# A change to a kernel

A Trainium2 kernel in Tile for eight cores. Each change is traced through the code before it is run; then its result is given, and at the end why.

## The inputs

From the reference program:

~~~python
D_MODEL = 2048
BATCH = 1
SEQ = 256
DEPTH = 2
CHUNK = 64
N_EVEN = (DEPTH + 1) // 2
N_ODD = DEPTH // 2
D_A = D_MODEL // 2
A_HEADS = 8
A_HEAD_DIM = D_A // A_HEADS
CONV_W = 4
LRU_C = 8.0
D_B = D_MODEL // 2
B_GROUPS = 8
B_GROUP_DIM = D_B // B_GROUPS
B_BLOCK = 128
C_HEADS = 8
C_HEAD_DIM = (D_MODEL // 2) // C_HEADS
D_C = C_HEADS * C_HEAD_DIM
SB_QBLOCK = 128
D_D = D_MODEL // 2
POOL_WINDOWS = (2, 4, 8, 16)
D_GROUPS = len(POOL_WINDOWS)
D_GROUP_DIM = D_D // D_GROUPS
D_FF = -(-8 * D_MODEL // (3 * 256)) * 256
ALPHA = (2 * DEPTH) ** 0.25
BETA = (8 * DEPTH) ** -0.25
EPS = 1e-5
kernel_name = "hybrid_rglru_gmlp_stickbreak_pool_deepnorm"
_first_inputs = setup_float32
_narrow_inputs = setup_float32
~~~

The reference program's inputs, by name, type and shape, before any split over the cores:

~~~text
x: bfloat16 [1, 256, 2048]
c: bfloat16 [1, 2048]
ada_w: bfloat16 [2, 2048, 12288]
ada_b: bfloat16 [2, 12288]
norm_g: bfloat16 [2, 2, 2048]
norm_b: bfloat16 [2, 2, 2048]
ffn_w_gate: bfloat16 [2, 2048, 5632]
ffn_w_up: bfloat16 [2, 2048, 5632]
ffn_w_down: bfloat16 [2, 5632, 2048]
ab_w_in: bfloat16 [1, 2048, 4096]
ab_conv_w: bfloat16 [1, 4, 1024]
ab_conv_b: bfloat16 [1, 1024]
ab_w_r: bfloat16 [1, 8, 128, 128]
ab_b_r: bfloat16 [1, 8, 128]
ab_w_i: bfloat16 [1, 8, 128, 128]
ab_b_i: bfloat16 [1, 8, 128]
ab_lambda: bfloat16 [1, 1024]
ab_vnorm_g: bfloat16 [1, 1024]
ab_vnorm_b: bfloat16 [1, 1024]
ab_w_s: bfloat16 [1, 8, 128, 128]
ab_b_s: bfloat16 [1, 8, 128]
ab_w_out: bfloat16 [1, 2048, 2048]
cd_w_in: bfloat16 [1, 2048, 4096]
cd_w_pool: bfloat16 [1, 4, 256, 256]
cd_pool_scale: bfloat16 [1, 1024]
cd_w_out: bfloat16 [1, 2048, 2048]
~~~

## The kernel

This version passes the check below.

~~~python
from concourse import mybir
import concourse.bass as bass
from concourse.masks import make_identity
BF = mybir.dt.bfloat16
F32 = mybir.dt.float32
ACT = mybir.ActivationFunctionType
OP = mybir.AluOpType
AX = mybir.AxisListType
ALL = ("core_a", "core_b", "hbm")
G8 = [list(range(8))]
H_Y0, H_R0, H_A0, H_A1, H_R1, H_Y1, H_R2 = 11, 17, 57, 64, 67, 83, 93
ALPHA = 4 ** 0.25
EPS = 1e-5
def input_shard_spec():
    return {
        "ffn_w_gate": (None, None, ALL),
        "ffn_w_up": (None, None, ALL),
        "ffn_w_down": (None, ALL, None),
        "ab_w_in": (None, ALL, None),
        "ab_w_out": (None, None, ALL),
        "cd_w_out": (None, None, ALL),
        "ab_w_r": (None, ALL, None, None),
        "ab_w_i": (None, ALL, None, None),
        "ab_b_r": (None, ALL, None),
        "ab_b_i": (None, ALL, None),
        "ab_lambda": (None, ALL),
        "ab_conv_w": (None, None, ALL),
        "ab_conv_b": (None, ALL),
        "ab_vnorm_g": (None, ALL),
        "ab_vnorm_b": (None, ALL),
        "ab_w_s": (None, ALL, None, None),
        "ab_b_s": (None, ALL, None),
        "norm_g": (None, None, ALL),
        "norm_b": (None, None, ALL),
    }
R_VG, R_VB, R_BS = 0, 32, 64
R_ADA, R_NG, R_NB, R_PS, R_CW, R_BR, R_BI, R_LAM, R_CB = 1, 33, 41, 65, 73, 77, 78, 79, 80
def kernel(tc, ins, outs):
    nc = tc.nc
    pid = nc.partition_id()
    with (
        tc.sbuf_pool(name="const", bufs=1) as cp,
        tc.sbuf_pool(name="wts", bufs=1) as wp,
        tc.sbuf_pool(name="acts", bufs=1) as ap,
        tc.sbuf_pool(name="scr", bufs=2) as sp,
        tc.psum_pool(name="mm", bufs=6) as pm,
        tc.psum_pool(name="aux", bufs=2) as pa,
        tc.manual_schedule(engines={mybir.EngineType.SP, mybir.EngineType.PE, mybir.EngineType.DVE, mybir.EngineType.Activation}),
    ):
        body(tc, nc, pid, ins, outs[0], cp, wp, ap, sp, pm, pa)
def body(tc, nc, pid, ins, out, cp, wp, ap, sp, pm, pa):
    V, S, T, P, SY = nc.vector, nc.scalar, nc.tensor, nc.gpsimd, nc.sync
    def mm():
        return pm.tile([128, 512], F32, name="mm")
    def aux(dt=F32):
        return pa.tile([128, 512 if dt == F32 else 1024], dt, name="aux", tag="aux")
    hist = []
    small, held = [], []
    def load(dst, src):
        i = SY.dma_start(out=dst, in_=src)
        for d_, s_ in small[:2] if len(hist) > 1 else ():
            SY.dma_start(out=d_, in_=s_)
            small.pop(0)
        n = 1
        for d in dst.shape:
            n *= d
        keep = 8 if len(hist) <= 20 else 3 if n > 170000 else 4
        if len(hist) >= keep:
            tc.add_manual_dep(
                i.ins, hist[-keep].ins.name,
                mybir.DependencyInfo(mybir.DependencyClass.Sync, mybir.DependencyReason.DATA),
                reason="keep few loads in flight")
        if held:
            tc.add_manual_dep(
                i.ins, held.pop().ins.name,
                mybir.DependencyInfo(mybir.DependencyClass.Sync, mybir.DependencyReason.DATA),
                reason="let an exchange go first")
        hist.append(i)
    W = {}
    QORD = (3, 0, 1, 2)
    def load_ada(l, t):
        v = ins["ada_w"][l].rearrange("(p k) (t n) -> p k t n", p=128, t=6)
        W["ada", l, t] = ts = []
        for h in range(2):
            t_ = wp.tile([128, 8, 256], BF, name="ada", bufs=6)
            ts.append(t_)
            for j in range(2):
                load(t_[:, 4 * j:4 * j + 4, :], v[:, 8 * h + 4 * j:8 * h + 4 * j + 4, t, bass.ds(pid * 256, 256)])
                yield
    def load_wout(l, name):
        v = ins[name][0].rearrange("(k p) n -> p k n", p=128)
        W["wout", l] = ts = []
        for h in range(4):
            t_ = wp.tile([128, 4, 256], BF, name="wout", bufs=4)
            ts.append(t_)
            load(t_[:], v[:, 4 * h:4 * h + 4, :])
            yield
    def load_gu(l):
        W["gu", l] = res = []
        for a, (c0, n) in enumerate(((0, 384), (384, 320))):
            res.append([[], []])
            for c in range(4):
                for h, nm in enumerate(("ffn_w_gate", "ffn_w_up")):
                    t_ = wp.tile([128, 4, n], BF, name=f"gu{a}", bufs=8)
                    res[-1][h].append(t_)
                    load(t_[:], ins[nm][l].rearrange("(k p) n -> p k n", p=128)[:, 4 * c:4 * c + 4, c0:c0 + n])
                    yield
    wd5 = wp.tile([128, 2048], BF, name="wd5")
    def load_wd(l):
        W["wd", l] = ws = []
        for k in range(6):
            n = 128 if k < 5 else 64
            t_ = wp.tile([128, 2048], BF, name="wd", bufs=5) if k < 5 else wd5
            ws.append(t_)
            for h in range(2):
                load(t_[0:n, h * 1024:(h + 1) * 1024], ins["ffn_w_down"][l][k * 128:k * 128 + n, h * 1024:(h + 1) * 1024])
                yield
    def load_win0():
        W["win", 0] = t_ = wp.tile([128, 2, 4096], BF, name="win")
        v = ins["ab_w_in"][0].rearrange("(k p) n -> p k n", p=128)
        for q in QORD:
            for h in range(2):
                c0 = q * 1024 + h * 512
                load(t_[:, :, c0:c0 + 512], v[:, :, c0:c0 + 512])
                yield
    def load_win1():
        W["win", 1] = t_ = wp.tile([128, 16, 512], BF, name="win1", tag="win")
        v = ins["cd_w_in"][0].rearrange("(k p) (t n) -> p k t n", p=128, t=4)
        for q in (1, 0, 2, 3):
            for h in range(4):
                load(t_[:, 4 * h:4 * h + 4, q * 128:(q + 1) * 128], v[:, 4 * h:4 * h + 4, q, bass.ds(pid * 128, 128)])
                yield
    def load_wpool():
        W["wpool"] = t_ = ap.tile([128, 4, 2, 256], BF, name="wpool", tag="wp", bufs=1)
        load(t_[:], ins["cd_w_pool"][0].rearrange("g (a p) e -> p g a e", p=128))
        yield
    def weights():
        for t in range(2):
            yield from load_ada(0, t)
        yield from load_win0()
        yield from load_ada(0, 2)
        yield from load_wout(0, "ab_w_out")
        yield from load_ada(0, 3)
        yield from load_ada(0, 4)
        yield from load_gu(0)
        yield from load_ada(0, 5)
        yield from load_wd(0)
        for l, t in ((1, 0), (1, 1)):
            yield from load_ada(l, t)
        yield from load_win1()
        yield from load_wout(1, "cd_w_out")
        yield from load_wpool()
        for t in range(2, 5):
            yield from load_ada(1, t)
        yield from load_gu(1)
        yield from load_ada(1, 5)
        yield from load_wd(1)
    stream = weights()
    count = [0]
    def pump(upto, hold=None):
        while count[0] < upto:
            next(stream, None)
            count[0] += 1
        if hold is not None and count[0] == upto:
            held.append(hold)
    idf = cp.tile([128, 128], F32, name="idf")
    make_identity(nc, idf[:])
    cc16 = cp.tile([128, 16], BF, name="cc16")
    S.dma_start(out=cc16[:], in_=ins["c"][0].rearrange("(p k) -> p k", p=128))
    xo = cp.tile([128, 2, 256], BF, name="xo")
    S.dma_start(out=xo[:], in_=ins["x"][0].rearrange("(t p) d -> p t d", p=128)[:, :, bass.ds(pid * 256, 256)])
    lamc = cp.tile([128, 1], BF, name="lamc")
    S.dma_start(out=lamc[:], in_=ins["ab_lambda"].rearrange("a p -> p a"))
    rowsa = cp.tile([128, 128], BF, name="rowsa")
    V.memset(rowsa[:], 0.0)
    rows = cp.tile([128, 128], BF, name="rows")
    V.memset(rows[:], 0.0)
    adab = ins["ada_b"].rearrange("l (t r) -> (l t) r", t=6)
    for j in range(2):
        S.dma_start(out=rowsa[12 * j:12 * j + 12, :], in_=adab[:, bass.ds(pid * 256 + j * 128, 128)])
    wri = cp.tile([128, 2, 128], BF, name="wri")
    wsr = cp.tile([128, 128], BF, name="wsr")
    small.extend((
        (rows[R_VG:R_VG + 1, :], ins["ab_vnorm_g"][:, :]),
        (rows[R_VB:R_VB + 1, :], ins["ab_vnorm_b"][:, :]),
        (rows[R_BS:R_BS + 1, :], ins["ab_b_s"][0]),
        (rows[R_NG:R_NG + 8, :], ins["norm_g"].rearrange("a b (j n) -> (a b j) n", j=2)),
        (rows[R_NB:R_NB + 8, :], ins["norm_b"].rearrange("a b (j n) -> (a b j) n", j=2)),
        (rows[R_PS:R_PS + 8, :], ins["cd_pool_scale"].rearrange("a (e n) -> (a e) n", e=8)),
        (rows[R_CW:R_CW + 4, :], ins["ab_conv_w"][0]),
        (rows[R_BR:R_BR + 1, :], ins["ab_b_r"][0]),
        (rows[R_BI:R_BI + 1, :], ins["ab_b_i"][0]),
        (rows[R_CB:R_CB + 1, :], ins["ab_conv_b"][:, :]),
        (wri[:, 0, :], ins["ab_w_r"][0, 0]),
        (wri[:, 1, :], ins["ab_w_i"][0, 0]),
        (wsr[:], ins["ab_w_s"][0, 0]),
    ))
    for _ in range(5):
        d_, s_ = small.pop(0)
        S.dma_start(out=d_, in_=s_)
    pump(16)
    win0 = W["win", 0]
    zs = [wp.tile([128, 8, 256], BF, name="zs", tag="wd", bufs=5) for _ in range(4)]
    idb = cp.tile([128, 128], BF, name="idb")
    V.tensor_copy(out=idb[:], in_=idf[:])
    th = sp.tile([128, 16], F32, name="thc", bufs=1)
    S.activation(out=th[:], in_=cc16[:], func=ACT.Tanh, scale=0.5)
    V.tensor_scalar(out=th[:], in0=th[:], scalar1=0.5, scalar2=0.5, op0=OP.mult, op1=OP.add)
    csil = cp.tile([128, 16], BF, name="csil")
    V.tensor_tensor(out=csil[:], in0=th[:], in1=cc16[:], op=OP.mult)
    la = cp.tile([128, 1], F32, name="la")
    S.activation(out=la[:], in_=lamc[:], func=ACT.Softplus, scale=-1.0)
    onf = cp.tile([128, 128], F32, name="onf")
    V.memset(onf[:], 1.0)
    warm = cp.tile([128, 1], F32, name="warm")
    S.activation(out=warm[:], in_=onf[:, 0:1], func=ACT.Gelu_apprx_tanh)
    onb = cp.tile([128, 1], BF, name="onb")
    V.memset(onb[:], 1.0)
    nhalf = cp.tile([128, 2], F32, name="nhalf")
    V.memset(nhalf[:], -0.5)
    px = pm.tile([128, 1024], BF, name="px", tag="mm")
    for j in range(2):
        for t in range(2):
            T.transpose(px[:, j * 256 + t * 128: j * 256 + t * 128 + 128], xo[:, t, j * 128:(j + 1) * 128], idb[:])
    ax = ap.tile([128, 2, 256], F32, name="ax", bufs=1)
    V.tensor_scalar(out=ax[:].rearrange("p a b -> p (a b)"), in0=px[:, 0:512], scalar1=ALPHA, scalar2=None, op0=OP.mult)
    adav = cp.tile([128, 2, 6, 2], F32, name="adav")
    def ada(l, t, fill=0):
        aw = W["ada", l, t]
        pz = aux()
        r0 = 6 * l + t
        T.matmul(pz[:, 0:2], lhsT=rowsa[:], rhs=idb[:, r0:r0 + 13:12], start=True, stop=True)
        for k in range(16):
            for j in range(2):
                T.matmul(pz[:, j:j + 1], lhsT=aw[k // 8][:, k % 8, j * 128:(j + 1) * 128], rhs=csil[:, k:k + 1],
                         start=False, stop=True, skip_group_check=True)
            if k in (7, 11) and fill:
                warmup(fill)
        V.tensor_copy(out=adav[:, l, t, :], in_=pz[:, 0:2])
    def warmup(n):
        pt = aux()
        for _ in range(n):
            T.matmul(pt[:], lhsT=idb[:], rhs=con["cdg"][:].rearrange("p a b -> p (a b)"), start=True, stop=True)
    def ng(l, s):
        return con["vecs"][:, R_NG + 4 * l + 2 * s:R_NG + 4 * l + 2 * s + 2]
    def nb(l, s):
        return con["vecs"][:, R_NB + 4 * l + 2 * s:R_NB + 4 * l + 2 * s + 2]
    def make_G(l, s):
        la_, t0 = (l, 3) if s == 0 else (l + 1, 0)
        gv = cp.tile([128, 3, 2], F32, name=f"gv{l}{s}")
        V.scalar_tensor_tensor(out=gv[:, 0, :], in0=adav[:, la_, t0 + 1, :], scalar=1.0, in1=ng(l, s), op0=OP.add, op1=OP.mult)
        V.scalar_tensor_tensor(out=gv[:, 1, :], in0=adav[:, la_, t0 + 1, :], scalar=1.0, in1=nb(l, s), op0=OP.add, op1=OP.mult)
        V.tensor_tensor(out=gv[:, 1, :], in0=gv[:, 1, :], in1=adav[:, la_, t0, :], op=OP.add)
        V.tensor_scalar(out=gv[:, 2, :], in0=gv[:, 0, :], scalar1=-1.0, scalar2=None, op0=OP.mult)
        return gv
    def gate1p(l, t):
        g = cp.tile([128, 2], F32, name=f"g1p{l}{t}")
        V.tensor_scalar(out=g[:], in0=adav[:, l, t, :], scalar1=1.0, scalar2=None, op0=OP.add)
        return g
    con, res = {}, {}
    def consts1():
        pv = aux(BF)
        T.transpose(pv[:, 0:128], rows[:], idb[:])
        vecs = cp.tile([128, 128], F32, name="vecs")
        V.tensor_copy(out=vecs[:], in_=pv[:, 0:128])
        pbc = aux()
        for i, r in enumerate((R_VG, R_VB, R_BS)):
            T.matmul(pbc[:, i * 128:(i + 1) * 128], lhsT=idb[:, r:r + 1].broadcast_to([128, 128]), rhs=rows[:], start=True, stop=True)
        vgb = cp.tile([128, 2, 128], BF, name="vgb")
        V.tensor_copy(out=vgb[:].rearrange("p a b -> p (a b)"), in_=pbc[:, 0:256])
        bsb = cp.tile([128, 128], F32, name="bsb")
        V.tensor_copy(out=bsb[:], in_=pbc[:, 256:384])
        pw = aux(BF)
        T.transpose(pw[:, 0:128], wsr[:], idb[:])
        wst = cp.tile([128, 128], BF, name="wst")
        V.tensor_copy(out=wst[:], in_=pw[:, 0:128])
        V.memset(wst[64:128, 0:64], 0.0)
        con.update(vecs=vecs, vgb=vgb, bsb=bsb, wst=wst)
    def consts2():
        vecs = con["vecs"]
        Kp = cp.tile([128, 2], F32, name="Kp")
        V.tensor_scalar(out=Kp[:, 0:1], in0=la[:], scalar1=4.0, scalar2=None, op0=OP.mult)
        V.tensor_scalar(out=Kp[:, 1:2], in0=la[:], scalar1=-4.0, scalar2=None, op0=OP.mult)
        hb = cp.tile([128, 2], F32, name="hb")
        V.tensor_scalar(out=hb[:], in0=vecs[:, R_BR:R_BR + 2], scalar1=0.5, scalar2=None, op0=OP.mult)
        cdg = cp.tile([128, 4, 128], BF, name="cdg")
        for j in range(4):
            V.tensor_scalar(out=cdg[:, j, :], in0=idb[:], scalar1=vecs[:, R_CW + j:R_CW + j + 1], scalar2=None, op0=OP.mult)
        ngb = cp.tile([128, 2, 8], F32, name="ngb")
        V.tensor_scalar(out=ngb[:, 0, :], in0=vecs[:, R_NG:R_NG + 8], scalar1=ALPHA, scalar2=None, op0=OP.mult)
        V.tensor_scalar(out=ngb[:, 1, :], in0=vecs[:, R_NB:R_NB + 8], scalar1=ALPHA, scalar2=None, op0=OP.mult)
        con.update(Kp=Kp, hb=hb, cdg=cdg, ngb=ngb)
    ada(0, 0)
    consts1()
    consts2()
    ada(0, 1, 1)
    sc1 = cp.tile([128, 2], F32, name="sc1")
    V.tensor_scalar(out=sc1[:], in0=adav[:, 0, 1, :], scalar1=1.0, scalar2=None, op0=OP.add)
    hT = ap.tile([128, 2, 256], BF, name="hT", tag="mb", bufs=1)
    for j in range(2):
        V.tensor_scalar(out=hT[:, j, :], in0=px[:, j * 256:(j + 1) * 256], scalar1=sc1[:, j:j + 1],
                        scalar2=adav[:, 0, 0, j:j + 1], op0=OP.mult, op1=OP.add)
    warmup(2)
    zr = [ap.tile([128, 2, 8, 256], BF, name="zr", tag="ev8", bufs=4) for _ in range(2)]
    mneg = cp.tile([128, 3, 128], BF, name="mneg")
    P.memset(mneg[:], 0.0)
    for b in (0, 2):
        P.affine_select(out=mneg[:, b, :], in_=mneg[:, b, :], pattern=[[1, 128]], compare_op=OP.is_gt, fill=-1e30,
                        base=0, channel_multiplier=-1)
    nu = cp.tile([128, 2, 128], F32, name="nu")
    P.memset(nu[:], -(128.0 ** 0.5))
    P.affine_select(out=nu[:, 0, :], in_=nu[:, 0, :], pattern=[[-1, 128]], compare_op=OP.is_ge, fill=0.0,
                    base=0, channel_multiplier=1)
    act5 = cp.tile([128, 256], BF, name="act5")
    P.memset(act5[64:128, :], 0.0)
    P.memset(wd5[64:128, :], 0.0)
    def stats_finish(rcv, n):
        tot = sp.tile([128, 4], F32, name="tot")
        V.tensor_reduce(out=tot[:], in_=rcv[:].rearrange("p r s -> p s r"), axis=AX.X, op=OP.add)
        mrs = sp.tile([128, 6], F32, name="mrs", bufs=2)
        V.tensor_scalar(out=mrs[:, 0:4], in0=tot[:], scalar1=1.0 / n, scalar2=None, op0=OP.mult)
        m2 = sp.tile([128, 2], F32, name="m2")
        V.tensor_tensor(out=m2[:], in0=mrs[:, 0:2], in1=mrs[:, 0:2], op=OP.mult)
        V.tensor_tensor(out=m2[:], in0=mrs[:, 2:4], in1=m2[:], op=OP.subtract)
        V.tensor_scalar(out=m2[:], in0=m2[:], scalar1=0.0, scalar2=EPS, op0=OP.max, op1=OP.add)
        P.tensor_tensor(out=mrs[:, 4:6], in0=m2[:], in1=nhalf[:], op=OP.pow)
        return mrs
    def residual_bufs():
        rcv = ap.tile([128, 2, 8, 258], BF, name="rcv", tag="ev8", bufs=4)
        ste = ap.tile([128, 8, 4], F32, name="ste", bufs=2)
        return rcv, ste
    def residual_norm(cc, sems, prs, ax, g1p, gvf, rcv, ste, hold):
        r = ap.tile([128, 2, 256], F32, name="r", bufs=1)
        snd = ap.tile([128, 2, 258], BF, name="snd", bufs=2)
        rb = ap.tile([128, 2, 2, 256], BF, name="rbf", bufs=1)
        for j in range(2):
            V.scalar_tensor_tensor(out=r[:, j, :], in0=prs(j), scalar=g1p[:, j:j + 1], in1=ax[:, j, :], op0=OP.mult, op1=OP.add)
            if j == 0:
                gv = gvf()
                for i, c in ((0, 2), (1, 1)):
                    V.tensor_copy(out=snd[:, :, 256 + i], in_=gv[:, c, :])
            S.activation(out=snd[:, j, 0:256], in_=r[:, j, :], func=ACT.Copy, scale=gv[:, 0, j:j + 1])
            i_ = cc.remote_dma_broadcast_einops(rcv[:, j], snd[:, j], remote_sem=sems[j], repeat="R p f -> S p R f")
            cc.wait_inc(sems[j], i_, acquire=[rcv[:, j]])
        e = stats_send(cc, sems[2], r, rb, ste)
        pump(16 + hold, e)
        return r
    def stats_send(cc, sem, r, rb, ste):
        st = ap.tile([128, 4], F32, name="st", bufs=2)
        pst = aux()
        for j in range(2):
            V.tensor_copy(out=rb[:, 0, j, :], in_=r[:, j, :])
            S.activation(out=rb[:, 1, j, :], in_=r[:, j, :], func=ACT.Square)
        for q in range(2):
            for t in range(2):
                for j in range(2):
                    T.matmul(pst[:, 2 * q + t:2 * q + t + 1], lhsT=rb[:, q, j, t * 128:(t + 1) * 128], rhs=onb[:, 0:1],
                             start=j == 0, stop=j == 1)
        e = V.tensor_copy(out=st[:], in_=pst[:, 0:4])
        i_ = cc.remote_dma_broadcast_einops(ste[:], st[:], remote_sem=sem, repeat="R p f -> S p R f")
        cc.wait_inc(sem, i_, acquire=[ste[:]])
        return e
    def stats_bcast(ste):
        mrs = res["mrs"] = stats_finish(ste, 2048)
        mb = ap.tile([128, 2, 256], F32, name="mb", tag="mb", bufs=1)
        for q in range(2):
            pb = aux()
            for t in range(2):
                T.matmul(pb[:, t * 128:(t + 1) * 128], lhsT=mrs[:, 4 * q + t:4 * q + t + 1].broadcast_to([128, 128]), rhs=idf[:], start=True, stop=True)
            if q == 0:
                V.tensor_copy(out=mb[:, 0, :], in_=pb[:, 0:256])
            else:
                S.activation(out=mb[:, 1, :], in_=pb[:, 0:256], func=ACT.Copy)
        return mb
    def next_ax(r, mb, l, s, eng=V):
        ax = ap.tile([128, 2, 256], F32, name="ax", bufs=1)
        eng.tensor_tensor(out=ax[:], in0=r[:], in1=mb[:, 0:1, :].broadcast_to([128, 2, 256]), op=OP.subtract)
        eng.tensor_tensor(out=ax[:], in0=ax[:], in1=mb[:, 1:2, :].broadcast_to([128, 2, 256]), op=OP.mult)
        for j in range(2):
            c = 4 * l + 2 * s + j
            eng.tensor_scalar(out=ax[:, j, :], in0=ax[:, j, :], scalar1=ngb[:, 0, c:c + 1], scalar2=ngb[:, 1, c:c + 1],
                            op0=OP.mult, op1=OP.add)
        return ax
    def ln_tile(ps, mb, a=0, b=128, shift=0, eng=None):
        z1 = sp.tile([128, 256], F32, name="z1", bufs=2)
        V.scalar_tensor_tensor(out=z1[a:b, :], in0=mb[a:b, 0, :], scalar=ps[a:b, 256:257], in1=ps[a:b, 0:256], op0=OP.mult, op1=OP.add)
        z2 = sp.tile([128, 256], F32, name="z2", bufs=2)
        (eng or V).tensor_tensor(out=z2[a - shift:b - shift, :], in0=z1[a:b, :], in1=mb[a:b, 1, :], op=OP.mult)
        return z2
    def half_k(pt, w, rcv, j):
        for R in range(8):
            T.matmul(pt[:, 0:258], lhsT=w(2 * R + j), rhs=rcv[:, j, R, :], start=(j == 0 and R == 0), stop=(j == 1 and R == 7))
    def ffn_hidden(rcv, ste, gu):
        act = ap.tile([128, 5, 256], BF, name="act", bufs=1)
        gl = ap.tile([128, 16, 128], BF, name="gl", tag="gl", bufs=1)
        def wsl(h, m):
            return lambda k: gu[m // 3][h][k // 4][:, k % 4, (m % 3) * 128:(m % 3) * 128 + 128]
        def epilogue(m, pg, pu, mb):
            bc = sp.tile([128, 2], F32, name="bc", bufs=3)
            S.activation(out=bc[:, 0:1], in_=pg[:, 257:258], func=ACT.Copy)
            S.activation(out=bc[:, 1:2], in_=pu[:, 257:258], func=ACT.Copy)
            zu = ln_tile(pu, mb, eng=P)
            zg = ln_tile(pg, mb)
            sg = sp.tile([128, 256], F32, name="sg", bufs=1)
            S.activation(out=sg[:], in_=zg[:], func=ACT.Silu, bias=bc[:, 0:1])
            V.scalar_tensor_tensor(out=act[:, m, :], in0=zu[:], scalar=bc[:, 1:2], in1=sg[:], op0=OP.add, op1=OP.mult)
        first = [mm() for _ in range(6)]
        for n, (c, j) in enumerate(((0, 0), (1, 0), (0, 1), (1, 1), (2, 0), (2, 1), (3, 0), (3, 1))):
            if c == 3 and j == 1:
                continue
            for i in range(6):
                w = wsl(i % 2, i // 2)
                ks = (4 * c + j, 4 * c + 2 + j) if c < 3 else (12, 14, 13, 15)
                for k in ks:
                    T.matmul(first[i][:, 0:258], lhsT=w(k), rhs=rcv[:, k % 2, k // 2, :], start=k == 0, stop=k == 15)
            if n == 3:
                mb = stats_bcast(ste)
        for m in range(3):
            epilogue(m, first[2 * m], first[2 * m + 1], mb)
        for c in range(4):
            for h in range(2):
                V.tensor_copy(out=gl[:, 4 * c:4 * c + 4, h * 64:(h + 1) * 64], in_=gu[1][h][c][:, :, 256:320])
        for m in range(3, 5):
            pts = [mm(), mm()]
            for h in range(2):
                for j in range(2):
                    half_k(pts[h], wsl(h, m), rcv, j)
            epilogue(m, pts[0], pts[1], mb)
        pt = mm()
        for j in range(2):
            half_k(pt, lambda k: gl[:, k, :], rcv, j)
        bc = sp.tile([128, 2], F32, name="bc", bufs=3)
        S.activation(out=bc[0:64, 0:1], in_=pt[0:64, 257:258], func=ACT.Copy)
        S.activation(out=bc[0:64, 1:2], in_=pt[64:128, 257:258], func=ACT.Copy)
        zg = ln_tile(pt, mb, 0, 64)
        sg = sp.tile([128, 256], F32, name="sg", bufs=1)
        S.activation(out=sg[0:64, :], in_=zg[0:64, :], func=ACT.Silu, bias=bc[0:64, 0:1])
        zu = ln_tile(pt, mb, 64, 128, 64)
        V.scalar_tensor_tensor(out=act5[0:64, :], in0=zu[0:64, :], scalar=bc[0:64, 1:2], in1=sg[0:64, :], op0=OP.add, op1=OP.mult)
        return act, mb
    def ffn_bufs():
        snd2 = ap.tile([128, 2, 8, 256], BF, name="snd2", tag="ev8", bufs=4)
        rc2 = ap.tile([128, 2, 8, 256], BF, name="rc2", tag="ev8", bufs=4)
        return snd2, rc2
    def ffn_down(cc, sems, act, wd, snd2, rc2, gap, mid, holds=(None, None)):
        def part(pd, dt_, ks):
            for k in ks:
                T.matmul(pd[:, 0:256], lhsT=wd[k][:, dt_ * 128:(dt_ + 1) * 128], rhs=act[:, k, :] if k < 5 else act5[:],
                         start=k == 0, stop=k == 5)
        def evac(pd, j, s_):
            if s_ % 2 == 0:
                return V.tensor_copy(out=snd2[:, j, s_, :], in_=pd[:, 0:256])
            return S.activation(out=snd2[:, j, s_, :], in_=pd[:, 0:256], func=ACT.Copy)
        for j in range(2):
            s0 = 0
            if j == 0:
                s0 = 5
                pds = [mm() for _ in range(s0)]
                for s_ in range(s0):
                    part(pds[s_], 2 * s_, range(5))
                gap()
                for s_ in range(s0):
                    part(pds[s_], 2 * s_, (5,))
                    evac(pds[s_], 0, s_)
            for s_ in range(s0, 8):
                pd = mm()
                part(pd, 2 * s_ + j, range(6))
                e = evac(pd, j, s_)
            if holds[j]:
                pump(16 + holds[j], e)
            i_ = cc.remote_dma_broadcast_einops(rc2[:, j], snd2[:, j], remote_sem=sems[j], rearrange="R p S f -> S p R f")
            cc.wait_inc(sems[j], i_, acquire=[rc2[:, j]])
            if j == 0:
                mid()
        def prs(j):
            pr = mm()
            for R in range(8):
                T.matmul(pr[:, 0:256], lhsT=idb[:], rhs=rc2[:, j, R, :], start=R == 0, stop=R == 7)
            return pr[:, 0:256]
        return prs
    def out_proj(yev, qs, wks, late=lambda: None):
        pts = [mm(), mm()]
        for i, q in enumerate(qs):
            for j in range(2):
                if i == 1 and j == 1:
                    late()
                for R in range(8):
                    T.matmul(pts[j][:, 0:256], lhsT=wks(q, R, j), rhs=yev[q][:, R, :], start=i == 0 and R == 0, stop=i == 1 and R == 7)
        return lambda j: pts[j][:, 0:256]
    def zin(i):
        return zr[i // 2][:, i % 2]
    vse = ap.tile([128, 8, 4], F32, name="vse")
    ycol = ap.tile([128, 2, 256], BF, name="ycol", bufs=2)
    yev = [ap.tile([128, 8, 256], BF, name="yev0", tag=g, bufs=1) for g in ("gl", "wp")]
    rcv, ste = residual_bufs()
    with tc.collective(replica_groups=G8, shared_outs=[zr[0][:], zr[1][:], vse[:], yev[0][:], yev[1][:], rcv[:], ste[:]], sems=8) as cc:
        for i, q in enumerate(QORD):
            a, b = i // 2, i % 2
            for s2 in range(4):
                ps = mm()
                for h in range(2):
                    c0 = q * 1024 + (2 * s2 + h) * 128
                    for j in range(2):
                        T.matmul(ps[:, h * 256:(h + 1) * 256], lhsT=win0[:, j, c0:c0 + 128], rhs=hT[:, j, :], start=j == 0, stop=j == 1)
                dst = zs[i][:, 2 * s2:2 * s2 + 2, :].rearrange("p a b -> p (a b)")
                if s2 % 2 == 0:
                    V.tensor_copy(out=dst, in_=ps[:])
                else:
                    e = S.activation(out=dst, in_=ps[:], func=ACT.Copy)
            if i:
                pump(15 + i, e)
            i_ = cc.remote_dma_broadcast_einops(zr[a][:, b], zs[i][:], remote_sem=cc.sems[min(i, 2)], rearrange="R p S f -> S p R f")
            if i < 2:
                cc.wait_inc(cc.sems[i], i_, acquire=[zr[a][:, b]])
            elif i == 3:
                cc.wait_inc(cc.sems[2], 2 * i_, acquire=[zr[a][:]])
        vecs, vgb, bsb, wst, Kp, hb, cdg, ngb = (con[n] for n in ("vecs", "vgb", "bsb", "wst", "Kp", "hb", "cdg", "ngb"))
        pvb = mm()
        for t in range(2):
            for R in range(8):
                T.matmul(pvb[:, t * 128:(t + 1) * 128], lhsT=zin(0)[:, R, t * 128:(t + 1) * 128], rhs=idb[:], start=R == 0, stop=R == 7)
        vg = ap.tile([128, 2, 128], F32, name="vg")
        vst = ap.tile([128, 4], F32, name="vst")
        for t in range(2):
            S.activation(out=vg[:, t, :], in_=pvb[:, t * 128:(t + 1) * 128], func=ACT.Gelu_apprx_tanh, accum_out=vst[:, t:t + 1])
        for t in range(2):
            vsq = sp.tile([128, 128], F32, name="vsq", bufs=1)
            e = V.scalar_tensor_tensor(out=vsq[:], in0=vg[:, t, :], scalar=1.0, in1=vg[:, t, :], op0=OP.mult, op1=OP.mult,
                                       accum_out=vst[:, 2 + t:3 + t])
        pump(16 + 3, e)
        i_ = cc.remote_dma_broadcast_einops(vse[:], vst[:], remote_sem=cc.sems[3], repeat="R p f -> S p R f")
        cc.wait_inc(cc.sems[3], i_, acquire=[vse[:]])
        S.activation(out=warm[:], in_=onf[:, 0:1], func=ACT.Exp)
        pxa = mm()
        for R in range(8):
            T.matmul(pxa[:, 0:256], lhsT=idb[:], rhs=zin(1)[:, R, :], start=R == 0, stop=R == 7)
        xap = ap.tile([128, 260], BF, name="xap", tag="mg")
        V.memset(xap[:, 0:4], 0.0)
        V.tensor_copy(out=xap[:, 4:260], in_=pxa[:, 0:256])
        pcv = aux()
        for j in range(4):
            T.matmul(pcv[:, 0:256], lhsT=cdg[:, j, :], rhs=xap[:, 1 + j:257 + j], start=j == 0, stop=j == 3)
        xc = ap.tile([128, 256], BF, name="xc")
        V.tensor_scalar(out=xc[:], in0=pcv[:, 0:256], scalar1=vecs[:, R_CB:R_CB + 1], scalar2=None, op0=OP.add)
        pri = aux()
        for q in range(2):
            T.matmul(pri[:, q * 256:(q + 1) * 256], lhsT=wri[:, q, :], rhs=xc[:], start=True, stop=True)
        tri = ap.tile([128, 2, 256], F32, name="tri", tag="ma")
        for q in range(2):
            S.activation(out=tri[:, q, :], in_=pri[:, q * 256:(q + 1) * 256], func=ACT.Tanh, scale=0.5, bias=hb[:, q:q + 1])
        Tt = ap.tile([128, 256], F32, name="Tt", tag="mc")
        S.activation(out=Tt[:], in_=tri[:, 0, :], func=ACT.Tanh, scale=Kp[:, 0:1], bias=Kp[:, 0:1])
        ix = sp.tile([128, 256], F32, name="ix", bufs=1)
        V.scalar_tensor_tensor(out=ix[:], in0=tri[:, 1, :], scalar=1.0, in1=xc[:], op0=OP.add, op1=OP.mult)
        av = sp.tile([128, 256], F32, name="av", bufs=1)
        S.activation(out=av[:], in_=tri[:, 0, :], func=ACT.Exp, scale=Kp[:, 1:2], bias=Kp[:, 1:2])
        qd = sp.tile([128, 256], F32, name="qd", bufs=1)
        V.tensor_tensor(out=qd[:], in0=av[:], in1=av[:], op=OP.mult)
        V.scalar_tensor_tensor(out=qd[:], in0=qd[:], scalar=1.0, in1=Tt[:], op0=OP.add, op1=OP.mult)
        S.activation(out=qd[:], in_=qd[:], func=ACT.Sqrt, scale=0.25)
        pga, pub = mm(), mm()
        for i, pt in ((3, pub), (2, pga)):
            for R in range(8):
                T.matmul(pt[:, 0:256], lhsT=idb[:], rhs=zin(i)[:, R, :], start=R == 0, stop=R == 7)
        gub = ap.tile([128, 256], F32, name="gub", tag="me")
        S.activation(out=gub[:], in_=pub[:, 0:256], func=ACT.Gelu_apprx_tanh)
        gga = ap.tile([128, 256], F32, name="gga", tag="md")
        S.activation(out=gga[:], in_=pga[:, 0:256], func=ACT.Gelu_apprx_tanh)
        mrs = stats_finish(vse, 1024)
        vn = ap.tile([128, 2, 128], BF, name="vn")
        for t in range(2):
            V.tensor_scalar(out=vn[:, t, :], in0=vg[:, t, :], scalar1=mrs[:, t:t + 1], scalar2=mrs[:, 4 + t:5 + t],
                            op0=OP.subtract, op1=OP.mult)
        V.tensor_tensor(out=vn[:], in0=vn[:], in1=vgb[:, 0:1, :].broadcast_to([128, 2, 128]), op=OP.mult)
        V.tensor_tensor(out=vn[:], in0=vn[:], in1=vgb[:, 1:2, :].broadcast_to([128, 2, 128]), op=OP.add)
        V.tensor_tensor(out=ix[:], in0=ix[:], in1=qd[:], op=OP.mult)
        hs = sp.tile([128, 256], F32, name="hs", bufs=1)
        V.tensor_tensor_scan(out=hs[:], data0=av[:], data1=ix[:], initial=0.0, op0=OP.mult, op1=OP.add)
        psv = aux()
        for t in range(2):
            T.matmul(psv[:, t * 128:(t + 1) * 128], lhsT=vn[:, t, :], rhs=wst[:], start=True, stop=True)
        sv = sp.tile([128, 2, 128], F32, name="sv", tag="qd", bufs=1)
        V.tensor_tensor(out=sv[:], in0=psv[:, 0:256].rearrange("p (a b) -> p a b", a=2),
                        in1=bsb[:].unsqueeze(1).broadcast_to([128, 2, 128]), op=OP.add)
        V.tensor_tensor(out=ycol[:, 1, :], in0=sv[:].rearrange("p a b -> p (a b)"), in1=gub[:], op=OP.mult)
        e = V.tensor_tensor(out=ycol[:, 0, :], in0=hs[:], in1=gga[:], op=OP.mult)
        pump(16 + H_Y0, e)
        for q in (1, 0):
            i_ = cc.remote_dma_broadcast_einops(yev[q][:], ycol[:, q, :], remote_sem=cc.sems[4], repeat="R p f -> S p R f")
        cc.wait_inc(cc.sems[4], 2 * i_, acquire=[yev[0][:], yev[1][:]])
        pump(16 + 16)
        warmup(6)
        ada(0, 2)
        g1p = gate1p(0, 2)
        ada(0, 3)
        gs = []
        def late0():
            ada(0, 4)
            gs.append(make_G(0, 0))
        prs = out_proj(yev, (1, 0), lambda q, R, j: W["wout", 0][2 * q + R // 4][:, R % 4, j * 128:(j + 1) * 128], late0)
        r = residual_norm(cc, cc.sems[5:8], prs, ax, g1p, lambda: gs[0], rcv, ste, H_R0)
    wtab = cp.tile([128, 8], F32, name="wtab")
    for g in range(4):
        P.memset(wtab[:, 2 * g:2 * g + 2], float(2 << g))
    wsel = cp.tile([128, 1], F32, name="wsel")
    V.tensor_copy(out=wsel[:], in_=wtab[:, bass.ds(pid, 1)])
    tms = sp.tile([128, 256], F32, name="tms", tag="z1", bufs=2)
    P.iota(tms[:], pattern=[[1, 256]], base=0, channel_multiplier=-1, allow_small_or_imprecise_dtypes=True)
    icn = sp.tile([128, 256], F32, name="icn", tag="z2", bufs=2)
    P.iota(icn[:], pattern=[[1, 256]], base=1, channel_multiplier=0, allow_small_or_imprecise_dtypes=True)
    V.tensor_scalar(out=icn[:], in0=icn[:], scalar1=wsel[:, 0:1], scalar2=None, op0=OP.min)
    V.reciprocal(out=icn[:], in_=icn[:])
    bge = sp.tile([128, 256], F32, name="bge", tag="z2", bufs=2)
    V.tensor_scalar(out=bge[:], in0=tms[:], scalar1=0.0, scalar2=None, op0=OP.is_ge)
    V.scalar_tensor_tensor(out=bge[:], in0=tms[:], scalar=wsel[:, 0:1], in1=bge[:], op0=OP.is_lt, op1=OP.mult)
    band = cp.tile([128, 384], BF, name="band")
    bnf = sp.tile([128, 256], F32, name="bnf", tag="z1", bufs=2)
    V.tensor_tensor(out=bnf[:], in0=bge[:], in1=icn[:], op=OP.mult)
    V.tensor_tensor(out=band[:, 0:128], in0=bnf[:, 0:128], in1=idf[:], op=OP.subtract)
    V.tensor_copy(out=band[:, 128:256], in_=bnf[:, 128:256])
    V.tensor_tensor(out=bnf[:, 0:128], in0=bge[:, 0:128], in1=icn[:, 128:256], op=OP.mult)
    V.tensor_tensor(out=band[:, 256:384], in0=bnf[:, 0:128], in1=idf[:], op=OP.subtract)
    snd2, rc2 = ffn_bufs()
    pump(16 + 32)
    act, mb = ffn_hidden(rcv, ste, W["gu", 0])
    def gap0():
        ada(0, 5)
        res["g1p"] = gate1p(0, 5)
    def between0():
        res["ax"] = next_ax(r, mb, 0, 0)
    def g01():
        ada(1, 0)
        ada(1, 1)
        warmup(2)
        return make_G(0, 1)
    wf = ap.tile([128, 8, 256], BF, name="wf", tag="gl", bufs=1)
    wgt = {}
    def fold_t(g):
        wgt[g] = sp.tile([128, 2, 2, 128], BF, name="wgt", bufs=2)
        pt = aux(BF)
        for e in range(2):
            for a in range(2):
                T.transpose(pt[:, e * 256 + a * 128:e * 256 + a * 128 + 128], W["wpool"][:, g, a, e * 128:(e + 1) * 128], idb[:])
        for e in range(2):
            V.tensor_scalar(out=wgt[g][:, e].rearrange("p a b -> p (a b)"), in0=pt[:, e * 256:(e + 1) * 256],
                            scalar1=vecs[:, R_PS + 2 * g + e:R_PS + 2 * g + e + 1], scalar2=None, op0=OP.mult)
    def fold_m(g):
        pt = mm()
        for a in range(2):
            for e in range(2):
                T.matmul(pt[:, a * 256:(a + 1) * 256], lhsT=wgt[g][:, e, a, :], rhs=W["wout", 1][2 + g // 2][:, (2 * g + e) % 4, :], start=e == 0, stop=e == 1)
        S.activation(out=wf[:, 2 * g:2 * g + 2, :].rearrange("p a b -> p (a b)"), in_=pt[:], func=ACT.Copy)
    def fold(gs):
        pump(16 + 77)
        fold_t(gs[0])
        for g in gs:
            if g < gs[-1]:
                fold_t(g + 1)
            fold_m(g)
    pump(16 + 56)
    rcv, ste = residual_bufs()
    with tc.collective(replica_groups=G8, shared_outs=[rc2[:], rcv[:], ste[:]], sems=5) as cc:
        prs = ffn_down(cc, cc.sems[0:2], act, W["wd", 0], snd2, rc2, gap0, between0, (H_A0, H_A1))
        r = residual_norm(cc, cc.sems[2:5], prs, res["ax"], res["g1p"], g01, rcv, ste, H_R1)
    pump(16 + 77)
    def zw(q):
        return lambda k: W["win", 1][:, k, q * 128:(q + 1) * 128]
    rcv0, ste0 = rcv, ste
    ycol = ap.tile([128, 2, 256], BF, name="ycol", bufs=2)
    yev = ap.tile([128, 2, 8, 256], BF, name="yev", tag="ev8", bufs=4)
    rcv, ste = residual_bufs()
    with tc.collective(replica_groups=G8, shared_outs=[yev[:], rcv[:], ste[:]], sems=5) as cc:
        zz = mm()
        T.matmul(zz[:, 0:384], lhsT=idb[:], rhs=mneg[:].rearrange("p a b -> p (a b)"), start=True, stop=True)
        pk, pq, pvv, pp = mm(), mm(), mm(), mm()
        warm = sp.tile([128, 1], F32, name="warm", bufs=1)
        S.activation(out=warm[:], in_=onf[:, 0:1], func=ACT.Softplus)
        for j in range(2):
            half_k(pk, zw(1), rcv0, j)
            half_k(pq, zw(0), rcv0, j)
        bkq = sp.tile([128, 2], F32, name="bc", bufs=3)
        for i, pt in ((0, pk), (1, pq)):
            S.activation(out=bkq[:, i:i + 1], in_=pt[:, 257:258], func=ACT.Copy)
        mb = stats_bcast(ste0)
        sc = 128 ** -0.5
        z1s = [sp.tile([128, 256], F32, name="z1", bufs=2) for _ in range(2)]
        for i, pt in ((0, pk), (1, pq)):
            V.scalar_tensor_tensor(out=z1s[i][:], in0=mb[:, 0, :], scalar=pt[:, 256:257], in1=pt[:, 0:256], op0=OP.mult, op1=OP.add)
        kqT = ap.tile([128, 2, 256], BF, name="kqT")
        for i in range(2):
            z2 = sp.tile([128, 256], F32, name="z2", bufs=2)
            V.tensor_tensor(out=z2[:], in0=z1s[i][:], in1=mb[:, 1, :], op=OP.mult)
            S.activation(out=kqT[:, i, :], in_=z2[:], func=ACT.Identity, bias=bkq[:, i:i + 1])
        for j in range(2):
            half_k(pvv, zw(2), rcv0, j)
        def finish(ps, name):
            z = ln_tile(ps, mb)
            o = ap.tile([128, 256], BF, name=name)
            V.tensor_scalar(out=o[:], in0=z[:], scalar1=ps[:, 257:258], scalar2=None, op0=OP.add)
            return o
        pvt = ap.tile([128, 2, 2, 128], BF, name="pvt")
        def to_tok(i, src):
            ptr = aux(BF)
            for t in range(2):
                T.transpose(ptr[:, t * 128:t * 128 + 128], src[:, t * 128:(t + 1) * 128], idb[:])
            V.tensor_copy(out=pvt[:, i].rearrange("p b c -> p (b c)"), in_=ptr[:, 0:256])
        T.matmul(zz[:, 0:256], lhsT=kqT[:, 0, 0:128], rhs=kqT[:, 1, :], start=False, stop=True, skip_group_check=True)
        T.matmul(zz[:, 256:384], lhsT=kqT[:, 0, 128:256], rhs=kqT[:, 1, 128:256], start=False, stop=True, skip_group_check=True)
        spm = ap.tile([128, 384], F32, name="spm")
        S.activation(out=spm[:], in_=zz[:, 0:384], func=ACT.Softplus, scale=sc)
        vT = finish(pvv, "vT")
        half_k(pp, zw(3), rcv0, 0)
        T.matmul(zz[:, 0:256], lhsT=nu[:, 0, :], rhs=spm[:, 0:256], start=False, stop=True, skip_group_check=True)
        T.matmul(zz[:, 128:256], lhsT=nu[:, 1, :], rhs=spm[:, 256:384], start=False, stop=True, skip_group_check=True)
        T.matmul(zz[:, 256:384], lhsT=nu[:, 0, :], rhs=spm[:, 256:384], start=False, stop=True, skip_group_check=True)
        wT = ap.tile([128, 384], BF, name="wT", tag="me")
        S.activation(out=wT[:], in_=zz[:, 0:384], func=ACT.Exp, scale=sc)
        half_k(pp, zw(3), rcv0, 1)
        to_tok(1, vT)
        pT = finish(pp, "pT")
        pav = mm()
        T.matmul(pav[:, 0:128], lhsT=pvt[:, 1, 0, :], rhs=wT[:, 0:128], start=True, stop=True)
        T.matmul(pav[:, 128:256], lhsT=pvt[:, 1, 0, :], rhs=wT[:, 128:256], start=True, stop=False)
        T.matmul(pav[:, 128:256], lhsT=pvt[:, 1, 1, :], rhs=wT[:, 256:384], start=False, stop=True)
        S.activation(out=ycol[:, 0, :], in_=pav[:, 0:256], func=ACT.Copy)
        i_ = cc.remote_dma_broadcast_einops(yev[:, 0], ycol[:, 0, :], remote_sem=cc.sems[0], repeat="R p f -> S p R f")
        cc.wait_inc(cc.sems[0], i_, acquire=[yev[:, 0]])
        to_tok(0, pT)
        ppl = mm()
        T.matmul(ppl[:, 0:128], lhsT=pvt[:, 0, 0, :], rhs=band[:, 0:128], start=True, stop=True)
        T.matmul(ppl[:, 128:256], lhsT=pvt[:, 0, 0, :], rhs=band[:, 128:256], start=True, stop=False)
        T.matmul(ppl[:, 128:256], lhsT=pvt[:, 0, 1, :], rhs=band[:, 256:384], start=False, stop=True)
        e = V.tensor_copy(out=ycol[:, 1, :], in_=ppl[:, 0:256])
        pump(16 + H_Y1, e)
        i_ = cc.remote_dma_broadcast_einops(yev[:, 1], ycol[:, 1, :], remote_sem=cc.sems[1], repeat="R p f -> S p R f")
        cc.wait_inc(cc.sems[1], i_, acquire=[yev[:, 1]])
        pump(16 + 89)
        fold((0, 1, 2, 3))
        ax = next_ax(r, mb, 0, 1, P)
        ada(1, 2)
        g1p = gate1p(1, 2)
        prs = out_proj([yev[:, 0], yev[:, 1]], (0, 1), lambda q, R, j: wf[:, R, j * 128:(j + 1) * 128] if q else W["wout", 1][R // 4][:, R % 4, j * 128:(j + 1) * 128])
        def g10():
            ada(1, 3)
            ada(1, 4)
            return make_G(1, 0)
        r = residual_norm(cc, cc.sems[2:5], prs, ax, g1p, g10, rcv, ste, H_R2)
    snd2, rc2 = ffn_bufs()
    pump(16 + 121)
    for nm_, c0, f, tags in (("na", 4, ALPHA, ("av", "ix")), ("gb", 6, 1.0, ("hs", "qd"))):
        pgb = aux()
        for i, c in enumerate((R_NG + c0, R_NG + c0 + 1, R_NB + c0, R_NB + c0 + 1)):
            T.matmul(pgb[:, i * 128:(i + 1) * 128], lhsT=idb[:, c:c + 1].broadcast_to([128, 128]), rhs=rows[:], start=True, stop=True)
        res[nm_] = tl = [sp.tile([128, 256], F32, name=nm_, tag=g, bufs=1) for g in tags]
        for i in range(2):
            S.activation(out=tl[i][:], in_=pgb[:, i * 256:(i + 1) * 256], func=ACT.Copy, scale=f)
    pax = aux()
    for t in range(2):
        for j in range(2):
            T.transpose(pax[:, t * 256 + j * 128:t * 256 + j * 128 + 128], r[:, j, t * 128:(t + 1) * 128], idf[:])
    res["rt"] = ap.tile([128, 2, 256], F32, name="axt", tag="rbf", bufs=1)
    S.activation(out=res["rt"][:].rearrange("p a b -> p (a b)"), in_=pax[:], func=ACT.Copy)
    warmup(3)
    act, mb = ffn_hidden(rcv, ste, W["gu", 1])
    def gap1():
        ada(1, 5)
        g1p = gate1p(1, 5)
        pgr = aux()
        for j in range(2):
            T.matmul(pgr[:, j * 128:(j + 1) * 128], lhsT=g1p[:, j:j + 1].broadcast_to([128, 128]), rhs=idf[:], start=True, stop=True)
        gr = ap.tile([128, 256], F32, name="gr", tag="mc")
        S.activation(out=gr[:], in_=pgr[:, 0:256], func=ACT.Copy)
        res["gr"] = gr
    def between1():
        axt, na, mrs = res["rt"], res["na"], res["mrs"]
        for t in range(2):
            P.tensor_scalar(out=axt[:, t, :], in0=axt[:, t, :], scalar1=mrs[:, t:t + 1], scalar2=mrs[:, 4 + t:5 + t], op0=OP.subtract, op1=OP.mult)
        for i, op in ((0, OP.mult), (1, OP.add)):
            P.tensor_tensor(out=axt[:], in0=axt[:], in1=na[i][:].unsqueeze(1).broadcast_to([128, 2, 256]), op=op)
        res["axt"] = axt
    ste = ap.tile([128, 8, 4], F32, name="ste", bufs=2)
    oev = ap.tile([128, 2, 8, 256], BF, name="oev", tag="ev8", bufs=4)
    with tc.collective(replica_groups=G8, shared_outs=[rc2[:], ste[:], oev[:]], sems=5) as cc:
        ffn_down(cc, cc.sems[0:2], act, W["wd", 1], snd2, rc2, gap1, between1)
        gb, axt, gr = res["gb"], res["axt"], res["gr"]
        st = ap.tile([128, 8], F32, name="st8", bufs=1)
        rt = ap.tile([128, 2, 256], F32, name="rt", tag="r", bufs=1)
        rg = ap.tile([128, 2, 256], F32, name="rg", tag="mb", bufs=1)
        for j in range(2):
            po = mm()
            jj = slice(j * 128, j * 128 + 128)
            for t in range(2):
                for R in range(8):
                    T.matmul(po[:, t * 128:(t + 1) * 128], lhsT=rc2[:, j, R, t * 128:(t + 1) * 128], rhs=idb[:], start=R == 0, stop=R == 7)
                x1 = sp.tile([128, 128], F32, name="x1", tag="z1", bufs=2)
                V.tensor_tensor(out=x1[:], in0=po[:, t * 128:(t + 1) * 128], in1=gr[:, jj], op=OP.mult)
                V.scalar_tensor_tensor(out=rt[:, t, jj], in0=x1[:], scalar=1.0, in1=axt[:, t, jj], op0=OP.mult, op1=OP.add,
                                       accum_out=st[:, 2 * j + t:2 * j + t + 1])
                sq = sp.tile([128, 128], F32, name="sq", tag="z2", bufs=2)
                S.activation(out=sq[:], in_=rt[:, t, jj], func=ACT.Square, accum_out=st[:, 4 + 2 * j + t:5 + 2 * j + t])
        st4 = ap.tile([128, 4], F32, name="st", bufs=2)
        V.tensor_tensor(out=st4[:].rearrange("p (q t) -> p q t", q=2), in0=st[:].rearrange("p (q j t) -> p q j t", q=2, j=2)[:, :, 0, :],
                        in1=st[:].rearrange("p (q j t) -> p q j t", q=2, j=2)[:, :, 1, :], op=OP.add)
        st = st4
        i_ = cc.remote_dma_broadcast_einops(ste[:], st[:], remote_sem=cc.sems[2], repeat="R p f -> S p R f")
        cc.wait_inc(cc.sems[2], i_, acquire=[ste[:]])
        for t in range(2):
            V.tensor_tensor(out=rg[:, t, :], in0=rt[:, t, :], in1=gb[0][:], op=OP.mult)
        mrs = stats_finish(ste, 2048)
        nm = sp.tile([128, 2], F32, name="nm")
        V.scalar_tensor_tensor(out=nm[:], in0=mrs[:, 0:2], scalar=-1.0, in1=mrs[:, 4:6], op0=OP.mult, op1=OP.mult)
        ot = ap.tile([128, 2, 256], BF, name="ot", tag="me")
        for t in range(2):
            z1 = sp.tile([128, 256], F32, name="z1", bufs=2)
            V.scalar_tensor_tensor(out=z1[:], in0=gb[0][:], scalar=nm[:, t:t + 1], in1=gb[1][:], op0=OP.mult, op1=OP.add)
            V.scalar_tensor_tensor(out=ot[:, t, :], in0=rg[:, t, :], scalar=mrs[:, 4 + t:5 + t], in1=z1[:], op0=OP.mult, op1=OP.add)
            i_ = cc.remote_dma_broadcast_einops(oev[:, t], ot[:, t], remote_sem=cc.sems[3 + t], repeat="R p f -> S p R f")
            cc.wait_inc(cc.sems[3 + t], i_, acquire=[oev[:, t]])
        for t in range(2):
            SY.dma_start(out=out[0, t * 128:(t + 1) * 128, :].rearrange("p (r n) -> p r n", r=8), in_=oev[:, t])
~~~

## The check

Each version is built for the chip and then run in the instruction-level simulator with its race detector on. The run must end, and the outputs must be finite and agree with the reference within bounds. A version can fail by a data race, a semaphore race, a deadlock, NaN or inf, wrong values, a read of memory that it has not written, or a refusal by the build. The simulator fills memory that was never written with NaN and refuses most reads of bytes that still belong to an earlier tile. Tile gives a tile its slot at its first write; tiles of one tag take their slots in the order in which the code first writes them, while other ready work may be reordered; a deadlock over slots is found when the kernel is built.

## Change 1, to the kernel above

~~~diff
--- before.py
+++ after.py
@@ -58,8 +58,8 @@
     small, held = [], []
     def load(dst, src):
         i = SY.dma_start(out=dst, in_=src)
-        for d_, s_ in small[:2] if len(hist) > 1 else ():
-            SY.dma_start(out=d_, in_=s_)
+        if hist and small:
+            SY.dma_start(out=small[0][0], in_=small[0][1])
             small.pop(0)
         n = 1
         for d in dst.shape:
@@ -202,6 +202,8 @@
     win0 = W["win", 0]
     zs = [wp.tile([128, 8, 256], BF, name="zs", tag="wd", bufs=5) for _ in range(4)]
     idb = cp.tile([128, 128], BF, name="idb")
+    wrm = ap.tile([128, 512], BF, name="wrm", tag="mc")
+    P.memset(wrm[:], 0.0)
     V.tensor_copy(out=idb[:], in_=idf[:])
     th = sp.tile([128, 16], F32, name="thc", bufs=1)
     S.activation(out=th[:], in_=cc16[:], func=ACT.Tanh, scale=0.5)
@@ -240,7 +242,7 @@
     def warmup(n):
         pt = aux()
         for _ in range(n):
-            T.matmul(pt[:], lhsT=idb[:], rhs=con["cdg"][:].rearrange("p a b -> p (a b)"), start=True, stop=True)
+            T.matmul(pt[:], lhsT=idb[:], rhs=wrm[:], start=True, stop=True)
     def ng(l, s):
         return con["vecs"][:, R_NG + 4 * l + 2 * s:R_NG + 4 * l + 2 * s + 2]
     def nb(l, s):
@@ -291,8 +293,6 @@
         V.tensor_scalar(out=ngb[:, 1, :], in0=vecs[:, R_NB:R_NB + 8], scalar1=ALPHA, scalar2=None, op0=OP.mult)
         con.update(Kp=Kp, hb=hb, cdg=cdg, ngb=ngb)
     ada(0, 0)
-    consts1()
-    consts2()
     ada(0, 1, 1)
     sc1 = cp.tile([128, 2], F32, name="sc1")
     V.tensor_scalar(out=sc1[:], in0=adav[:, 0, 1, :], scalar1=1.0, scalar2=None, op0=OP.add)
@@ -300,7 +300,7 @@
     for j in range(2):
         V.tensor_scalar(out=hT[:, j, :], in0=px[:, j * 256:(j + 1) * 256], scalar1=sc1[:, j:j + 1],
                         scalar2=adav[:, 0, 0, j:j + 1], op0=OP.mult, op1=OP.add)
-    warmup(2)
+    consts1()
     zr = [ap.tile([128, 2, 8, 256], BF, name="zr", tag="ev8", bufs=4) for _ in range(2)]
     mneg = cp.tile([128, 3, 128], BF, name="mneg")
     P.memset(mneg[:], 0.0)
@@ -509,6 +509,8 @@
                     e = S.activation(out=dst, in_=ps[:], func=ACT.Copy)
             if i:
                 pump(15 + i, e)
+            else:
+                consts2()
             i_ = cc.remote_dma_broadcast_einops(zr[a][:, b], zs[i][:], remote_sem=cc.sems[min(i, 2)], rearrange="R p S f -> S p R f")
             if i < 2:
                 cc.wait_inc(cc.sems[i], i_, acquire=[zr[a][:, b]])
@@ -542,6 +544,7 @@
             T.matmul(pcv[:, 0:256], lhsT=cdg[:, j, :], rhs=xap[:, 1 + j:257 + j], start=j == 0, stop=j == 3)
         xc = ap.tile([128, 256], BF, name="xc")
         V.tensor_scalar(out=xc[:], in0=pcv[:, 0:256], scalar1=vecs[:, R_CB:R_CB + 1], scalar2=None, op0=OP.add)
+        mrs = stats_finish(vse, 1024)
         pri = aux()
         for q in range(2):
             T.matmul(pri[:, q * 256:(q + 1) * 256], lhsT=wri[:, q, :], rhs=xc[:], start=True, stop=True)
@@ -566,7 +569,6 @@
         S.activation(out=gub[:], in_=pub[:, 0:256], func=ACT.Gelu_apprx_tanh)
         gga = ap.tile([128, 256], F32, name="gga", tag="md")
         S.activation(out=gga[:], in_=pga[:, 0:256], func=ACT.Gelu_apprx_tanh)
-        mrs = stats_finish(vse, 1024)
         vn = ap.tile([128, 2, 128], BF, name="vn")
         for t in range(2):
             V.tensor_scalar(out=vn[:, t, :], in0=vg[:, t, :], scalar1=mrs[:, t:t + 1], scalar2=mrs[:, 4 + t:5 + t],
~~~

### Trace

1. The diff, in order.
 - `load`: one small DMA per load once `hist` is non-empty, instead of two once it holds more than one.
 - `wrm`: new `[128, 512]` BF tile from `ap` (bufs=1), `tag="mc"`, zeroed by `P.memset`.
 - `warmup`: `rhs` becomes `wrm[:]` instead of `con["cdg"]`.
 - `consts1()` and `consts2()` leave the place before `ada(0, 1, 1)`. `consts1()` replaces `warmup(2)` after hT; `consts2()` goes into the first trip of the QORD loop.
 - `mrs = stats_finish(vse, 1024)` moves from after `gga` to after `xc`.

2. Small loads. `small` holds 13 entries; the `for _ in range(5)` loop issues 5 on the Activation queue, leaving 8. `pump(16)` makes 16 loads. The first has an empty `hist`; loads 2 to 9 issue one each, so the 8th (`wsr`) goes out with load 9. All of `rows`, `wri` and `wsr` are therefore written before `consts1` is traced, and the dependencies on them are tracked.

3. `consts1` after hT. Is anything it defines read earlier? `ada(0, 0)` and `ada(0, 1, 1)` read `rowsa`, `idb`, `csil` and weights. `ada(0, 1, 1)` calls `warmup(1)` at k = 7 and 11, which now reads `wrm`, not `cdg`. hT reads `px`, `sc1` and `adav`. `vecs`, `vgb`, `bsb`, `wst` are unpacked from `con` after the QORD loop, where `consts2()` has already run at i = 0. Each name has its writer first.

4. `consts2` inside the collective. It writes Kp, hb, cdg and ngb on DVE, reading `la`, `vecs` and `idb`, all local. It opens no PSUM tile and uses no semaphore of `cc`. The send of `zs[0]` follows in the code and waits on the zs evacuations only for its data.

5. `stats_finish` earlier. It reads `vse`, whose `cc.wait_inc(cc.sems[3], ...)` is already above `xc`. Can DVE block a peer there? The vst send depends on `vg` and `vsq`, which precede it on every core. `mrs` has bufs=2 and stays in use until `vn`; the next `stats_finish` comes in `ffn_hidden`. The move closes with no cycle.

6. `wrm` as an operand. Memset on Pool into SBUF is allowed; the matmul takes BF lhsT `[128,128]` and BF rhs `[128,512]` into one 2 KiB bank, F32. 512 x 2 B = 1024 B, the size of an F32 `[128,256]`, so the slot does not grow.

7. Tag "mc". Who else uses it? `Tt = ap.tile([128, 256], F32, name="Tt", tag="mc")` and later `gr` in `gap1`. The pool is opened with bufs=1 and neither tile overrides it, so there is one slot: first wrm, then Tt, then gr. Does wrm die before Tt is first written?

8. Readers of wrm, in code order: the two `warmup(1)` in `ada(0, 1, 1)`, then `warmup(6)` after `pump(16 + 16)`, `warmup(2)` in `g01`, and `warmup(3)` before the second `ffn_hidden`. Tt is first written by `S.activation(out=Tt[:], ...)` in the first collective, before the last three. A tile's slot is released only after all its accessors, so that activation waits for PE to finish `warmup(6)`, `warmup(2)` and `warmup(3)`.

9. Can PE reach `warmup(6)` without Tt? PE, DVE and Activation are under `manual_schedule`, so each keeps code order. On DVE, `V.scalar_tensor_tensor(out=qd[:], ..., in1=Tt[:])` precedes the writes of `vn`. On PE, `T.matmul(psv..., lhsT=vn[:, t, :], ...)` precedes `warmup(6)`. Hence Tt waits for warmup, warmup stands behind psv, psv waits for vn, vn stands behind qd, and qd waits for Tt. Activation is blocked too, since `av`, `gub` and `gga` follow Tt. The cycle is closed, and `warmup(3)`, a whole layer later, only makes it longer.

10. Could it instead surface as a stale read in `warmup(6)`, with Tt having taken the bytes? That needs the slot handed over while wrm still has pending readers. The slot goes over at first write and only once released, so the wait comes before any such read. The earlier code avoided this by reading `cdg`, a `const` tile with its own tag.

11. Weighing: the small loads, the moved constants and the moved statistics all close. The one-slot tag "mc" shared by wrm and Tt gives a cycle on every schedule, visible when slots are assigned during the build. The forecast is a deadlock over slots.

Verdict before the run: it deadlocks (chance of passing: 3 in 100).

### Result

The version deadlocked.

~~~text
concourse.bass_interp.DeadlockException: Deadlock detected!
Tile Tt_510 (needed by I-511, InstActivation from kernel.py::555) is waiting for a slot of tag 'mc' of pool 'acts' (bufs=1); all of that tag's slots are held by wrm_180.
If the tiles on a line above must be live at the same time, raise bufs= for their tag or give some of them another tag.
Core 0, ins I-515, InstActivation from kernel.py::559 deadlocked waiting for instruction I-511, InstActivation from kernel.py::555 to start in instruction I-515
Core 0, ins I-517, InstTensorTensor from kernel.py::561 deadlocked waiting for instruction I-515, InstActivation from kernel.py::559 to complete in instruction I-517
Core 0, ins I-518, InstTensorScalarPtr from kernel.py::562 deadlocked waiting for instruction I-511, InstActivation from kernel.py::555 to complete in instruction I-518
Core 0, ins I-518, InstTensorScalarPtr from kernel.py::562 deadlocked waiting for instruction I-517, InstTensorTensor from kernel.py::561 to complete in instruction I-518
Core 0, ins I-519, InstActivation from kernel.py::563 deadlocked waiting for instruction I-518, InstTensorScalarPtr from kernel.py::562 to complete in instruction I-519
Core 0, ins I-519, InstActivation from kernel.py::563 deadlocked waiting for instruction I-515, InstActivation from kernel.py::559 to start in instruction I-519
Core 0, ins I-539, InstActivation from kernel.py::569 deadlocked waiting for instruction I-519, InstActivation from kernel.py::563 to start in instruction I-539
Core 0, ins I-541, InstActivation from kernel.py::571 deadlocked waiting for instruction I-539, InstActivation from kernel.py::569 to start in instruction I-541
Core 0, ins I-543, InstTensorScalarPtr from kernel.py::574 deadlocked waiting for instruction I-518, InstTensorScalarPtr from kernel.py::562 to start in instruction I-543
Core 0, ins I-544, InstTensorScalarPtr from kernel.py::574 d
~~~

## Trying a fix

Steps 7 to 9 found this fault: `Tt_510`, needed by I-511, waits for the one 'mc' slot that `wrm_180` holds. A repair must end `wrm` before `Tt`. Only the warmups in `ada(0, 1, 1)` run before `cdg` exists; later ones can read `cdg` again, at no space cost.

~~~diff
--- before.py
+++ after.py
@@ -243,5 +243,5 @@
         pt = aux()
         for _ in range(n):
-            T.matmul(pt[:], lhsT=idb[:], rhs=wrm[:], start=True, stop=True)
+            T.matmul(pt[:], lhsT=idb[:], rhs=con["cdg"][:].rearrange("p a b -> p (a b)") if "cdg" in con else wrm[:], start=True, stop=True)
     def ng(l, s):
         return con["vecs"][:, R_NG + 4 * l + 2 * s:R_NG + 4 * l + 2 * s + 2]
~~~

The last readers of `wrm` become the two `warmup(1)` calls in `ada(0, 1, 1)`, ahead of every instruction on the path to `Tt`, so the slot is free by then. `warmup(6)` and later calls find `cdg` in `con`, written by `consts2()` in the first QORD trip. No tile or byte is added. The remaining risk is a fault hidden behind the deadlock, in the moved constants or statistics; their reads all follow their writers, so a pass is likely. Chance of passing: 90 in 100.

The patched version passed the check.

The run confirms that the slot cycle is gone and that no fault behind it stops the check; the patched version was not run on a chip. The patch cures the fault. It gives up `wrm` for the late warmups, which read `cdg` as before the change. "A repair must end `wrm` before `Tt`" is too narrow: the message also offers more `bufs` or another tag, and with a tag of its own `wrm` would not hold the slot of `Tt`; neither was tried. "ahead of every instruction on the path to `Tt`" is too wide: `ada(0, 0)` stands before both `warmup(1)` calls and feeds hT.

## Why change 1 failed

The rule, from the check's text and the message: with bufs=1 a tag has one slot, given at first write, and the next tile of the tag waits until the last use of the one that holds it. That last use must therefore not stand behind the waiting write. Before the change `warmup` read `cdg`, a `const` tile under its own tag, so no warmup could hold the slot of `Tt`.

On a chip. The build stops while the instructions are being ordered, so no program exists and nothing reaches a chip.

The trace in hindsight. Steps 7 to 9 decided it, and they hold. The counts in steps 2 and 8 recount: 13 less 5 leaves 8 small loads, issued by loads 2 to 9, and the late warmups have 6, 2 and 3 matmuls. Step 10's doubt is settled: the result is a slot wait, with no stale read. The thinner small loads, moved constants and moved statistics that steps 2 to 5 cleared remain in the patched version, which passed with them together.

To carry over. When a new tile joins an existing tag, list its accessors, reads and writes, including those inside helper functions called later. Check that none of them waits, through data or through the code order that an engine keeps, for the first write of the tile that takes its slot next. With bufs=1 that is the next tile of the tag. A reader that merely comes later in the code is harmless if nothing makes it wait for that write.
